# A change to a kernel

A Trainium2 kernel in Tile. Each change is traced through the code before it is run; then its result is given, and at the end why.

## The inputs

From the reference program:

~~~python
D_MODEL = 1024
BATCH = 1
SEQ = 512
DEPTH = 1
CHUNK = 64
EPS = 1e-6
A_HEADS = 8
A_DK = 128
A_DV = 256
CONV_W = 4
B_HEADS = 4
B_DK = 256
B_DV = 512
ROPE_BASE = 10000.0
D_FF = 4 * D_MODEL
A_QK = A_HEADS * A_DK
A_V = A_HEADS * A_DV
B_QK = B_HEADS * B_DK
B_V = B_HEADS * B_DV
IN_SIZES = (A_QK, A_QK, A_V, A_V, A_HEADS, A_HEADS, B_QK, B_QK, B_V, B_V, D_MODEL, D_MODEL)
D_IN = sum(IN_SIZES)
kernel_name = "hybrid_gdn_retention_sandwich_block"
_drawn_inputs = setup_inputs
def setup_inputs(seed: int = 0) -> dict:
    key = jax.random.key(seed)
    ks = jax.random.split(key, 16)
    L = DEPTH
    def nrm(k, shape, fan_in):
        return jax.random.normal(k, shape, jnp.float32) * fan_in ** -0.5
    def gain(k, shape):
        return 1.0 + 0.05 * jax.random.normal(k, shape, jnp.float32)
    x = jax.random.normal(ks[0], (BATCH, SEQ, D_MODEL), jnp.float32)
    dt = jnp.exp(jax.random.uniform(ks[8], (L, A_HEADS), jnp.float32,
                                    minval=math.log(1e-3), maxval=math.log(1e-1)))
    dt_bias = dt + jnp.log(-jnp.expm1(-dt))
    a_log = jnp.log(jax.random.uniform(ks[9], (L, A_HEADS), jnp.float32, minval=1.0, maxval=16.0))
    return {
        "x": x,
        "norm_mix_pre": gain(ks[1], (L, D_MODEL)),
        "norm_mix_post": gain(ks[2], (L, D_MODEL)),
        "norm_mlp_pre": gain(ks[3], (L, D_MODEL)),
        "norm_mlp_post": gain(ks[4], (L, D_MODEL)),
        "w_in": nrm(ks[5], (L, D_MODEL, D_IN), D_MODEL),
        "conv_a": nrm(ks[6], (L, CONV_W, 2 * A_QK + A_V), CONV_W),
        "a_log": a_log,
        "dt_bias": dt_bias,
        "norm_a": gain(ks[7], (L, A_DV)),
        "norm_b": gain(ks[10], (L, B_V)),
        "w_br_a": nrm(ks[11], (L, A_V, D_MODEL), A_V),
        "w_br_b": nrm(ks[12], (L, B_V, D_MODEL), B_V),
        "w_out": nrm(ks[13], (L, D_MODEL, D_MODEL), D_MODEL),
        "w_up": nrm(ks[14], (L, D_MODEL, D_FF), D_MODEL),
        "w_down": nrm(ks[15], (L, D_FF, D_MODEL), D_FF),
    }
def setup_inputs(seed=0):
    import zlib
    import numpy as np
    out = dict(_drawn_inputs(seed))
    spreads = {}
    factors = {}
    for name, (base, spread) in spreads.items():
        noise = np.random.default_rng([zlib.crc32(name.encode()), seed]).standard_normal(out[name].shape)
        drawn = base * np.exp(spread * noise) if base else spread * noise
        out[name] = __import__('jax').numpy.asarray(drawn.astype(out[name].dtype))
    for name, factor in factors.items():
        out[name] = (out[name] * factor).astype(out[name].dtype)
    return out
~~~

## The kernel

This version passes the check below. Parts that the changes do not touch are left out, as marked.

~~~python
import itertools
from contextlib import ExitStack
import numpy as np
import concourse.bass as bass
import concourse.tile as tile
from concourse import mybir
from concourse._compat import with_exitstack
F32 = mybir.dt.float32
F32R = mybir.dt.float32r
I32 = mybir.dt.int32
BF16 = mybir.dt.bfloat16
AF = mybir.ActivationFunctionType
ALU = mybir.AluOpType
PSUM = bass.MemoryType.PSUM
DRAM = bass.MemoryType.DRAM
P = 128
T = 512
D = 1024
EPS = 1e-6
OFF_QA, OFF_KA, OFF_VA, OFF_ZA = 0, 1024, 2048, 4096
OFF_BA = 6144
OFF_QB, OFF_KB, OFF_VB, OFF_GB = 6160, 7184, 8208, 10256
OFF_GA, OFF_GBR = 12304, 13328
DFF = 4096
# ... lines 25 to 35 left out
    same = (s // 64) == (t // 64)
# ... lines 37 to 49 left out
def hybrid_block_kernel(ctx: ExitStack, tc: tile.TileContext, a: dict, out: bass.AP):
# ... lines 51 to 55 left out
    cp = ctx.enter_context(tc.tile_pool(name="cp", bufs=1))
    ring = ctx.enter_context(tc.tile_pool(name="ring", bufs=3))
# ... lines 58 to 61 left out
    act = ctx.enter_context(tc.tile_pool(name="act", bufs=2))
    sm = ctx.enter_context(tc.tile_pool(name="sm", bufs=2))
    seen, passed = (sm.tile([1, 80], F32, tag=f"mark{i}", name="mark", bufs=1) for i in range(2))
    psm = ctx.enter_context(tc.tile_pool(name="psm", bufs=4, space=PSUM))
    psx = ctx.enter_context(tc.tile_pool(name="psx", bufs=4, space=PSUM))
    dr = ctx.enter_context(tc.tile_pool(name="dr", bufs=2, space=DRAM))
    def mm3(ps, lhs, rhs, first, last):
        lh, ll = lhs
        rh, rl = rhs
        nc.tensor.matmul(ps, lh, rh, start=first, stop=False)
        nc.tensor.matmul(ps, lh, rl, start=False, stop=False)
        nc.tensor.matmul(ps, ll, rh, start=False, stop=last)
    def weights(src, k0, nk, c0, ncols, keep=None, paced=True):
# ... lines 75 to 77 left out
        raw = pool.tile([P, 1024], F32, tag=tag, name="raw", bufs=2)
# ... lines 79 to 81 left out
        )
        copies, adds = trickle.pop(0) if paced and i >= 13 and trickle else ([], [])
        with tc.issue_after(load.ins):
            for copy in copies:
                copy()
        wts = split_weights(raw, n, nk, keep, 200 if i >= 6 else 0)
        for pair in adds:
            k = next(marks)
# ... lines 90 to 94 left out
    def accumulate(dst, src):
        tc.keep_in_program_order(nc.gpsimd.dma_start(dst, src, accum_op=ALU.add))
    def split_weights(raw, n, nk, keep=None, ahead=200):
        if keep is None:
            hi = ring.tile([P, 1024], F32R, tag="whi", name="whi")
            lo = ring.tile([P, 1024], F32R, tag="wlo", name="wlo")
        else:
            hi, lo = keep
        with tc.high_priority(ahead):
# ... lines 104 to 109 left out
    class BlockSums:
        def __init__(self, src, c1, c2, tag, krow0=0):
            def block(kh, c):
                rows = slice((krow0 + 4 * kh) * P, (krow0 + 4 * kh + 4) * P)
                return src[rows, c : c + 512].rearrange("(k p) c -> p k c", p=P)
            self.w12, self.first = block(0, c2), [block(0, c1), block(0, c1), block(1, c2), block(1, c1)]
            self.t = [dr.tile([P, 4, 512], F32, tag=f"{tag}{i}", name="sums", bufs=1) for i in range(4)]
        def copies(self):
            def copy(i, k):
                nc.sync.dma_start(self.t[i][:, k : k + 2, :], self.first[i][:, k : k + 2, :])
            return [lambda i=i, k=k: copy(i, k) for i in (2, 1, 3, 0) for k in (0, 2)]
        def adds(self):
            for i, k in itertools.product((2, 0, 1, 3), (0, 2)):
                src = (self.w12, self.t[2], self.w12, self.t[1])[i]
                yield self.t[i][:, k : k + 2, :], src[:, k : k + 2, :]
        def weights(self, i, ks, keep=None):
            return block_weights(self.t[i - 1][:, 2 * ks : 2 * ks + 2, :], keep)
    def block_weights(block, keep=None):
        n = next(loads)
        pool, tag = raw_pools[n % len(raw_pools)]
        raw = pool.tile([P, 1024], F32, tag=tag, name="raw", bufs=2)
        nc.sync.dma_start(raw.rearrange("p (k c) -> p k c", k=2), block)
        return split_weights(raw, 1024, 2, keep)
    def seven(src, c1, c2, sums, product, temp, out, krow0=0):
        def bank(pool):
            if pool is psx:
                return [psx.tile([P, T], F32, tag="dl", name="dl", bufs=3) for _ in range(2)]
            return [psm.tile([P, T], F32, tag="mm", name="mm") for _ in range(2)]
        def plain(pss, x, kh, c, first):
            for ks in range(2):
                product(pss, x, ks, weights(src, krow0 + 4 * kh + 2 * ks, 2, c, 512, paced=False), first)
        def summed(pss, x, i, first):
            for ks in range(2):
                product(pss, x, ks, sums.weights(i, ks), first)
# ... lines 144 to 168 left out
    def seven_rows(src, c1, c2, sums, product, temp, acc, done, keeps, krow0):
        def bank(pool, tag, bufs):
            return [pool.tile([P, T], F32, tag=tag, name=tag, bufs=bufs) for _ in range(2)]
        def plain(pss, x, kh, c, first):
            for ks in range(2):
                product(pss, x, ks, weights(src, krow0 + 4 * kh + 2 * ks, 2, c, 512, paced=False), first)
        def summed(pss, x, i, first):
            for ks in range(2):
                product(pss, x, ks, sums.weights(i, ks), first)
        def row_by_row(pss, x, i, first, then):
            wts = [sums.weights(i, ks, next(keeps)) for ks in range(2)]
            for t in range(2):
                for ks in range(2):
                    product(pss, x, ks, wts[ks], first, [t])
                then(t)
        def add(th, ch, u, op, rows=range(2)):
            for t in rows:
                dst = acc(2 * th + t, ch)
                nc.vector.tensor_tensor(dst, dst, u[t], op)
# ... lines 188 to 212 left out
        def right(t):
            with tc.high_priority(400):
                add(1, 1, d, ALU.subtract, [t])
        def left(t):
            with tc.high_priority(100):
                add(1, 0, d, ALU.add, [t])
            done(2 + t, (1, 0))
# ... lines 220 to 240 left out
    def feature_major(src, xs, c0, ncols, kts, krow0=0, paced=True):
        nf = ncols // P
        pss = [psm.tile([P, xs[0].shape[2]], F32, tag="mm", name="mm") for _ in range(nf)]
        step = 1024 // ncols
        for k0 in range(0, kts, step):
            wh, wl = weights(src, krow0 + k0, step, c0, ncols, paced=paced)
            for f in range(nf):
                fs = slice(f * P, (f + 1) * P)
                for kk in range(step):
                    kt = k0 + kk
                    mm3(
                        pss[f],
                        (wh[:, kk, fs], wl[:, kk, fs]),
                        (xs[0][:, kt, :], xs[1][:, kt, :]),
                        kt == 0,
                        kt == kts - 1,
                    )
        return pss
    def token_major(src, lhs, c0, kts, krow0=0):
        pss = [psm.tile([P, T], F32, tag="mm", name="mm") for _ in range(4)]
# ... lines 261 to 274 left out
    def x_tile(kt):
        return [x[:, kt, :] for x in xs]
    def rsqrt(xv, n, name):
        yi = sm.tile([P, n], I32, tag=f"rs_i{n}", name="rs_i")
        y = sm.tile([P, n], F32, tag=f"rs_{name}", name="rs_y")
        t = sm.tile([P, n], F32, tag=f"rs_t{n}", name="rs_t")
        nc.vector.tensor_scalar(yi, xv.bitcast(I32), 1, None, ALU.logical_shift_right)
        nc.vector.tensor_scalar(y.bitcast(I32), yi, -1, 1597463007, ALU.mult, ALU.add)
        for _ in range(3):
            nc.vector.scalar_tensor_tensor(t, y, -0.5, y, ALU.mult, ALU.mult)
            nc.vector.tensor_tensor(t, t, xv, ALU.mult)
            nc.vector.scalar_tensor_tensor(y, t, 1.5, y, ALU.add, ALU.mult)
        return y
    def split_from(ps, hi, lo, scale):
        done = nc.scalar.activation(hi, ps, AF.Copy, scale=scale)
        nc.vector.scalar_tensor_tensor(lo, ps, scale, hi, ALU.mult, ALU.subtract)
        return done
    cmat = cp.tile([P, 3 * P], F32, name="cmat")
    ident, tri = cmat[:, 0:P], cmat[:, P : 2 * P]
    ab = cp.tile([P, 16], F32, name="ab")
    ones = cp.tile([P, P], F32, name="ones")
    nc.vector.memset(ones, 1.0)
    later = cp.tile([P, P], F32R, name="later")
    vecs = cp.tile([P, 18], F32, name="vecs")
    convw = cp.tile([P, P], F32, name="convw")
    na, nb = vecs[:, 0:2], vecs[:, 2:18]
    def transpose(ps, src):
        nc.tensor.transpose(ps, src, ident)
    xs = [act.tile([P, 8, T], F32R, tag="actT", name="actT") for _ in range(2)]
    acc = cp.tile([P, 8, T], F32, name="acc")
    eg = cp.tile([P, 4, 8], F32, name="eg")
    neg_eg = cp.tile([P, 4, 8], F32, name="neg_eg")
    egl = cp.tile([P, 4, 8], F32, name="egl")
    beta = cp.tile([P, 4, 8], F32, name="beta")
    ghi = cp.tile([P, 4, 8], F32, name="ghi")
    glo = cp.tile([P, 4, 8], F32, name="glo")
    def root(v):
        n = v.shape[1]
        y = sm.tile([P, n], F32, tag=f"nr_y{n}", name="nr_y")
        nc.scalar.activation(y, v, AF.Sqrt)
        nc.vector.reciprocal(y, y)
        t = sm.tile([P, n], F32, tag=f"nr_t{n}", name="nr_t")
        nc.vector.scalar_tensor_tensor(t, y, -0.5, y, ALU.mult, ALU.mult)
        nc.vector.tensor_tensor(t, t, v, ALU.mult)
        nc.vector.scalar_tensor_tensor(y, t, 1.5, y, ALU.add, ALU.mult)
        return y
    def rows_to_features(xn, t, dst):
        tt = slice(t * P, (t + 1) * P)
        for half in range(2):
            ps = psx.tile([P, 4, P], F32, tag="dl", name="tr", bufs=3)
            for kk in range(4):
                k = half * 4 + kk
                transpose(ps[:, kk, :], xn[:, k * P : (k + 1) * P])
            ks = slice(half * 4, half * 4 + 4)
            nc.scalar.copy(dst[0][:, ks, tt], ps)
            nc.vector.tensor_tensor(dst[1][:, ks, tt], ps, dst[0][:, ks, tt], ALU.subtract)
    with tc.tile_pool(name="xp", bufs=2) as xp:
        one = xp.tile([1, P], F32, name="one", bufs=1)
        nc.vector.memset(one, 1.0)
        warm = xp.tile([P, T], BF16, name="warm", bufs=1)
        nc.vector.memset(warm, 0.0)
        first = xp.tile([1, 1], F32, name="first", bufs=1)
        nc.scalar.activation(first, one[:, 0:1], AF.Sqrt)
        nc.scalar.dma_start(ident, a["c_mat"][:, 0:P])
        wm_in = xp.tile([8, P], F32, name="wm_in", bufs=1)
        nc.scalar.dma_start(wm_in, a["norm_mix_pre"][0].rearrange("(k c) -> k c", c=P))
        pw = psx.tile([P, T], F32, tag="dl", name="dl", bufs=3)
        for _ in range(16):
            nc.tensor.matmul(pw, warm[:, 0:P], warm, start=True, stop=True)
        xts = [xp.tile([P, D], F32, tag="x", name="x", bufs=4) for _ in range(4)]
        wba = xp.tile([P, 8, 16], F32, name="wba", bufs=1)
        def normed(pair):
            for i in range(2):
                x = xts[2 * pair + i]
                junk = xp.tile([P, D], BF16, tag="junk", name="junk")
                v = xp.tile([P, 1], F32, tag="xv", name="xv")
# ... lines 351 to 353 left out
                for half in range(2):
                    xh = x[:, half * 512 : half * 512 + 512]
                    if half and i:
                        done = nc.scalar.activation(xh, xh, AF.Copy, scale=y)
                    else:
                        nc.vector.tensor_scalar(xh, xh, y, None, ALU.mult)
            return done
        def key_weights(k2):
            return weights(w_in, 2 * k2, 2, OFF_KA, 512)
        def load_rows(pair):
            for t in (2 * pair, 2 * pair + 1):
                nc.sync.dma_start(xts[t], x_d[t * P : (t + 1) * P, :])
# ... lines 366 to 368 left out
        vecs_in = xp.tile([P, P], F32, name="vecs_in")
# ... lines 370 to 372 left out
        conv_in = xp.tile([P, P], F32, name="conv_in")
# ... lines 374 to 376 left out
        wcol = xp.tile([P, 8], F32, name="wcol", bufs=1)
        pv = psx.tile([P, 4, P], F32, tag="dl", name="tr", bufs=3)
        nc.tensor.transpose(pv[:, 0, 0:8], wm_in, ident[0:8, 0:8])
        nc.vector.tensor_copy(wcol, pv[:, 0, 0:8])
        pba = psx.tile([P, 4, P], F32, tag="tr", name="pba", bufs=1).rearrange("p c n -> p (c n)")[0:32, :]
        pk0 = [psm.tile([P, T], F32, tag="mm", name="mm") for _ in range(4)]
        def token_features(pair):
            tt = slice(2 * pair * P, (2 * pair + 2) * P)
            done = []
            for k2 in range(4):
                ps = psx.tile([P, 2, 256], F32, tag="dl", name="tr", bufs=3)
# ... lines 388 to 395 left out
        def beta_decay(pair):
            tt = slice(256 * pair, 256 * pair + 256)
            for kt in range(8):
                for i in range(2):
                    nc.tensor.matmul(
                        pba[:, tt], wba2[:, kt, :], xs[i][:, kt, tt],
                        start=pair + kt + i == 0, stop=kt + i == 8, skip_group_check=pair == 1,
                    )
        def first_keys(k2, wts, pairs):
            for f, pair, kk in itertools.product(range(4), pairs, range(2)):
                tt = slice(256 * pair, 256 * pair + 256)
                fs = slice(f * P, (f + 1) * P)
                kt = 2 * k2 + kk
                for i in range(3):
                    nc.tensor.matmul(
                        pk0[f][:, tt], wts[i // 2][:, kk, fs], xs[i % 2][:, kt, tt],
                        start=pair + kt + i == 0, stop=kt + i == 9, skip_group_check=pair == 1,
                    )
# ... lines 414 to 419 left out
        wba2 = xp.tile([P, 8, 32], F32R, name="wba2", bufs=1)
# ... lines 421 to 426 left out
        pv = psx.tile([P, 4, P], F32, tag="dl", name="tr", bufs=3)
# ... lines 428 to 437 left out
        baT = xp.tile([32, T], F32, tag="baT", name="baT")
        nc.scalar.copy(baT, pba)
        pb = psx.tile([P, 4, P], F32, tag="dl", name="tr", bufs=3)
        for c in range(4):
            nc.tensor.transpose(pb[:, c, 0:32], baT[:, c * P : (c + 1) * P], ident[0:32, 0:32])
        ba = xp.tile([P, 4, 16], F32, tag="ba", name="ba")
# ... lines 444 to 448 left out
        z = xp.tile([P, 4, 8], F32, tag="sp_z", name="sp_z")
        dt_b = ab[:, 8:16].unsqueeze(1).to_broadcast([P, 4, 8])
        nc.vector.tensor_tensor(z, ba[:, :, 8:16], dt_b, ALU.add)
        e = xp.tile([P, 4, 8], F32, tag="sp_e", name="sp_e")
        nc.vector.scalar_tensor_tensor(e, z, -1.0, z, ALU.mult, ALU.max)
        nc.scalar.activation(e, e, AF.Exp, scale=-1.0)
        u = xp.tile([P, 4, 8], F32, tag="sp_u", name="sp_u")
        nc.vector.tensor_scalar(u, e, 1.0, None, ALU.add)
        lnu = xp.tile([P, 4, 8], F32, tag="sp_l", name="sp_l")
        nc.scalar.activation(lnu, u, AF.Ln)
        um1 = xp.tile([P, 4, 8], F32, tag="sp_m", name="sp_m")
# ... lines 460 to 464 left out
        ea = xp.tile([P, 8], F32, tag="sp_a", name="sp_a")
        tc.keep_in_program_order(nc.scalar.activation(ea, ab[:, 0:8], AF.Exp))
        g = xp.tile([P, 4, 8], F32, tag="sp_g", name="sp_g")
# ... lines 468 to 470 left out
        ghr = xp.tile([P, 4, 8], F32R, tag="sp_h", name="sp_h")
# ... lines 472 to 474 left out
        pg = psx.tile([P, 4, P], F32, tag="tr", name="tr", bufs=1)
# ... lines 476 to 484 left out
    def silu_rows(pss, zz):
        for t in range(4):
            th = zz[:, t, :]
            nc.scalar.activation(th, pss[t], AF.Tanh, scale=0.5)
            nc.vector.scalar_tensor_tensor(th, th, 1.0, pss[t], ALU.add, ALU.mult)
    def gate_rows(zz, o_t):
        for t in range(4):
            for ap, rs, cs in o_t(t):
                nc.vector.scalar_tensor_tensor(ap, ap, rs, zz[:, t, cs], ALU.mult, ALU.mult)
    def gated_features(o_t, norms):
        og = [act.tile([P, 4, T], F32R, tag="og", name="og") for _ in range(2)]
        for f in range(4):
            ps = psx.tile([P, 4, P], F32, tag="tr", name="tr", bufs=1)
            for t in range(4):
                transpose(ps[:, t, :], o_t.feature(t, f))
            split_from(ps.rearrange("p t c -> p (t c)"), og[0][:, f, :], og[1][:, f, :], norms(f))
        return og
    def branch_partial(w, og, krow0, paced=True):
        for half in range(2):
            yield half, feature_major(w, og, half * 512, 512, 4, krow0, paced)
    class Rows:
        def __init__(self, rows, feature):
            self.rows, self.feature = rows, feature
        def __call__(self, t):
            return self.rows(t)
    def conv_silu(ps, ch, dst, pool):
        raw = padded[next(convs) % 2]
        y = pool.tile([P, T], F32, tag="c_y", name="c_y", bufs=2)
        th = raw[:, 3 : T + 3]
        nc.scalar.copy(raw[:, 3 : T + 3], ps)
        def tap(j):
            return convw[:, j * 32 + ch : j * 32 + ch + 1]
# ... lines 517 to 524 left out
    def to_tokens(src):
        pt = psx.tile([P, 4, P], F32, tag="tr", name="tr", bufs=1)
        for c in range(4):
            transpose(pt[:, c, :], src[:, c * P : (c + 1) * P])
        return pt
    def sum_squares(pt, dst, junk):
        for c in range(4):
            nc.scalar.activation(junk[:, 0:P], pt[:, c, :], AF.Square, accum_out=dst[:, c : c + 1])
    def decays(h, pool, tag="dt", bufs=1):
        pd = psx.tile([P, T], F32, tag="dl", name="dl", bufs=3)
        for src in (ghi, glo):
            tg = pool.tile([P, 4, P], F32R, tag="tg", name="tg", bufs=2)
            for c in range(4):
                nc.scalar.activation(tg[:, c, :], tri, AF.Copy, scale=src[:, c, h : h + 1])
            nc.tensor.matmul(pd, later, tg.rearrange("p c n -> p (c n)"), start=src is ghi, stop=src is glo)
        dt = pool.tile([P, 4, P], F32, tag=tag, name="dt", bufs=bufs)
        nc.scalar.activation(dt, pd.rearrange("p (c n) -> p c n", c=4), AF.Exp)
        return dt
    def ya_partial(g2, og):
        for half, pss in branch_partial(w_br[0], og, 4 * g2, g2 < 3):
            for f in range(4):
                dst = acc[:, half * 4 + f, :]
                if g2 == 0:
                    nc.scalar.copy(dst, pss[f])
                else:
                    added = nc.vector.tensor_tensor(dst, dst, pss[f], ALU.add)
        return added if g2 else None
    with tc.tile_pool(name="pa", bufs=1) as pa:
        kf = pa.tile([P, 8, T], F32, name="kf")
        kd = pa.tile([P, 32, P], F32, name="kd")
        rt = pa.tile([P, 32, P], F32, name="rt")
        rinv = pa.tile([P, 32], F32, name="rinv")
        br = pa.tile([P, 32], F32, name="br")
        mt = acc.rearrange("p k t -> p (k t)").rearrange("p (n c) -> p n c", c=P)
        nc.gpsimd.memset(rt, 0.0)
        dt_d = dr.tile([8, P, 4, P], F32, tag="dt", name="dt_d", bufs=1)
        def keys(g4, pool, pss=None):
            ssk = pool.tile([P, 16], F32, tag="ssk", name="ssk")
            ns = slice(16 * g4, 16 * g4 + 16)
            pss = pss or feature_major(w_in, xs, OFF_KA + g4 * 512, 512, 8)
            for i in range(4):
                h = 4 * g4 + i
                conv_silu(pss[i], 8 + h, kf[:, h, :], pool)
                pt = to_tokens(kf[:, h, :])
                junk = pool.tile([P, 256], BF16, tag="junk", name="junk")
                sum_squares(pt, ssk[:, 4 * i : 4 * i + 4], junk)
                nc.scalar.copy(kd[:, 4 * h : 4 * h + 4, :], pt)
            nc.vector.tensor_scalar(ssk, ssk, EPS, None, ALU.add)
            r = rsqrt(ssk, 16, "k")
            beta_g = beta[:, :, 4 * g4 : 4 * g4 + 4].transpose([0, 2, 1])
            nc.vector.tensor_tensor(
                br[:, ns].rearrange("p (h c) -> p h c", h=4), beta_g, r.rearrange("p (h c) -> p h c", h=4), ALU.mult
            )
            nc.vector.tensor_tensor(br[:, ns], br[:, ns], r, ALU.mult)
            nc.vector.tensor_tensor(rinv[:, ns], r, ssk, ALU.mult)
            for i in range(4):
                h = 4 * g4 + i
                dt = decays(h, pool, "st", 2)
                pk = psx.tile([P, 4, P], F32, tag="dl", name="dl", bufs=3)
                for c in range(4):
                    kc = kf[:, h, c * P : (c + 1) * P]
                    nc.tensor.matmul(pk[:, c, :], kc, kc, start=True, stop=True)
                for c in range(4):
                    n = 4 * h + c
                    nc.vector.scalar_tensor_tensor(
                        mt[:, n, :], pk[:, c, :], br[:, n : n + 1], dt[:, c, :], ALU.mult, ALU.mult
                    )
                k4 = kd[:, 4 * h : 4 * h + 4, :]
                nc.vector.tensor_tensor(k4, k4, dt[:, :, P - 1 : P].to_broadcast([P, 4, P]), ALU.mult)
                nc.scalar.dma_start(dt_d[h], dt)
        def base_inverse(pool):
            scr_m, scr_r, scr_t = (dr.tile([4, 32, 1024], F32, tag=f"scr{i}", name="scr", bufs=1) for i in range(3))
            for b in range(4):
                bs = slice(32 * b, 32 * b + 32)
                nc.gpsimd.dma_start(scr_m[b].rearrange("n (m c) -> m n c", m=32), mt[bs, :, bs])
            mrb = act.tile([P, 2, 1024], F32, tag="og", name="mrb")
            mb, rb = mrb[:, 0, :], mrb[:, 1, :]
            nc.gpsimd.memset(rb, 0.0)
            nc.gpsimd.memset(rb[:, 0:1024:33], 1.0)
            nc.gpsimd.dma_start(mb, scr_m.rearrange("b n e -> (b n) e"))
            tmp = pool.tile([P, 256], F32, tag="vn", name="tmp")
            mb3 = mb.rearrange("p (m c) -> p m c", m=32)
            rb3 = rb.rearrange("p (c i) -> p c i", c=32)
            for j in range(31):
                nr, ni = 31 - j, j + 1
                t3 = tmp[:, : nr * ni].rearrange("p (c i) -> p c i", c=nr)
                nc.vector.tensor_tensor(
                    t3,
                    mb3[:, j, j + 1 : 32].unsqueeze(2).to_broadcast([P, nr, ni]),
                    rb3[:, j, 0:ni].unsqueeze(1).to_broadcast([P, nr, ni]),
                    ALU.mult,
                )
                nc.vector.tensor_tensor(rb3[:, j + 1 : 32, 0:ni], rb3[:, j + 1 : 32, 0:ni], t3, ALU.subtract)
            nc.vector.tensor_copy(mb3, rb3.transpose([0, 2, 1]))
            nc.gpsimd.dma_start(scr_t.rearrange("b n e -> (b n) e"), mb)
            nc.gpsimd.dma_start(scr_r.rearrange("b n e -> (b n) e"), rb)
            for b in range(4):
                bs = slice(32 * b, 32 * b + 32)
                nc.gpsimd.dma_start(rt[bs, :, bs], scr_t[b].rearrange("n (m c) -> m n c", m=32))
            return scr_r
        def double_blocks(pool, scr_r, m0):
            rn = pool.tile([P, 8, 64], F32, tag="qf", name="rn", bufs=2)
            nc.gpsimd.memset(rn, 0.0)
            for b in range(3):
                bs = slice(32 * b, 32 * b + 32)
                cs = slice(32 * (b % 2), 32 * (b % 2) + 32)
                nc.gpsimd.dma_start(
                    rn[bs, :, cs], scr_r[b, m0 : m0 + 8].rearrange("n (m c) -> m n c", m=32)
                )
            def bank(w):
                ps = psx.tile([P, T], F32, tag="dl", name="dl", bufs=3)
                return ps[:, : 8 * w].rearrange("p (n c) -> p n c", n=8)
            pairs = [(slice(b, b + 32), slice(b + 32, b + 64)) for b in (0, 64)]
            ns = slice(m0, m0 + 8)
            y = pool.tile([P, 8, 64], F32, tag="dt", name="y")
            p1 = bank(32)
            for n in range(8):
                for lo, hi in pairs:
                    nc.tensor.matmul(p1[hi, n, :], mt[lo, m0 + n, hi], rn[lo, n, 0:32], start=True, stop=True)
            for lo, hi in pairs:
                nc.vector.tensor_copy(y[hi, :, 0:32], p1[hi])
            p2 = bank(32)
            mid = slice(32, 64)
            for n in range(8):
                for lo, hi in pairs:
                    nc.tensor.matmul(p2[lo, n, :], y[hi, n, 0:32], rt[hi, m0 + n, hi], start=True, stop=True)
                nc.tensor.matmul(p2[mid, n, :], rt[mid, m0 + n, mid], y[mid, n, 0:32], start=True, stop=True)
            for lo, hi in pairs:
                nc.vector.tensor_scalar(rt[lo, ns, hi], p2[lo], -1.0, None, ALU.mult)
            hi = slice(32, 64)
            nc.vector.tensor_scalar(rn[hi, :, 0:32], p2[hi], -1.0, None, ALU.mult)
            lo, hi = slice(0, 64), slice(64, 128)
            p3 = bank(64)
            for n in range(8):
                nc.tensor.matmul(p3[hi, n, :], mt[lo, m0 + n, hi], rn[lo, n, :], start=True, stop=True)
            nc.vector.tensor_copy(y[hi], p3[hi])
            p4 = bank(64)
            for n in range(8):
                nc.tensor.matmul(p4[lo, n, :], y[hi, n, :], rt[hi, m0 + n, hi], start=True, stop=True)
            nc.vector.tensor_scalar(rt[lo, ns, hi], p4[lo], -1.0, None, ALU.mult)
        def values_queries(g2, pool):
            h0 = 2 * g2
            vt = pool.tile([P, 2, 4, 256], F32, tag="vt", name="vt", bufs=2)
            pss = feature_major(w_in, xs, OFF_VA + h0 * 256, 512, 8)
            for f in range(4):
                hh, half = f // 2, f % 2
                pt = to_tokens(conv_silu(pss[f], 16 + 2 * h0 + f, None, pool))
                nc.vector.tensor_tensor(
                    vt[:, hh, :, half * P : (half + 1) * P],
                    pt,
                    rinv[:, 4 * (h0 + hh) : 4 * (h0 + hh) + 4].unsqueeze(2).to_broadcast([P, 4, P]),
                    ALU.mult,
                )
            qf = pool.tile([P, 2, T], F32, tag="qf", name="qf", bufs=2)
            at = pool.tile([P, 8, P], F32, tag="at", name="at")
            ssq = pool.tile([P, 8], F32, tag="ssq", name="ssq", bufs=2)
            pss = feature_major(w_in, xs, OFF_QA + h0 * P, 256, 8)
            for hh in range(2):
                h = h0 + hh
                conv_silu(pss[hh], h, qf[:, hh, :], pool)
                junk = pool.tile([P, 256], BF16, tag="junk", name="junk")
                sum_squares(to_tokens(qf[:, hh, :]), ssq[:, 4 * hh : 4 * hh + 4], junk)
                dt = pool.tile([P, 4, P], F32, tag="dt", name="dt")
                nc.gpsimd.dma_start(dt, dt_d[h])
                pk = psx.tile([P, 4, P], F32, tag="dl", name="dl", bufs=3)
                for c in range(4):
                    cs = slice(c * P, (c + 1) * P)
                    nc.tensor.matmul(pk[:, c, :], kf[:, h, cs], qf[:, hh, cs], start=True, stop=True)
                nc.vector.tensor_tensor(at[:, 4 * hh : 4 * hh + 4, :], pk, dt, ALU.mult)
            nc.gpsimd.affine_select(
                at, at, pattern=[[0, 8], [1, P]], compare_op=ALU.is_ge, fill=0.0, base=0, channel_multiplier=-1
            )
            nc.vector.tensor_scalar(ssq, ssq, EPS, None, ALU.add)
            rq = pool.tile([P, 8], F32, tag="rq", name="rq", bufs=2)
            nc.vector.tensor_scalar(rq, rsqrt(ssq, 8, "q"), float(P) ** -0.5, None, ALU.mult)
            return vt, qf, at, rq
        def recurrence(g2, vq, pool):
            vt, qf, at, rq = vq
            h0 = 2 * g2
            sso = pool.tile([P, 8], F32, tag="sso", name="sso")
            state = None
            def bank():
                return psx.tile([P, 2, 256], F32, tag="dl", name="dl", bufs=3)
            for c in range(4):
                cs = slice(c * P, (c + 1) * P)
                nn = [4 * (h0 + hh) + c for hh in range(2)]
                vx = vt[:, :, c, :]
                if c:
                    ks = bank()
                    for hh in range(2):
                        nc.tensor.matmul(ks[:, hh, :], kf[:, h0 + hh, cs], state[:, hh, :], start=True, stop=True)
                    for hh in range(2):
                        nc.vector.scalar_tensor_tensor(
                            vx[:, hh, :], ks[:, hh, :], neg_eg[:, c, h0 + hh : h0 + hh + 1], vx[:, hh, :],
                            ALU.mult, ALU.add,
                        )
# ... lines 721 to 723 left out
                vn = pool.tile([P, 2, 256], F32, tag="vn", name="vn")
# ... lines 725 to 727 left out
                if c < 3:
# ... lines 729 to 731 left out
                    state = pool.tile([P, 2, 256], F32, tag="st", name="st", bufs=2)
                    if c:
                        for hh in range(2):
                            nc.vector.scalar_tensor_tensor(
                                state[:, hh, :], prev[:, hh, :], egl[:, c, h0 + hh : h0 + hh + 1], pc[:, hh, :],
                                ALU.mult, ALU.add,
                            )
                    else:
                        nc.vector.tensor_copy(state, pc)
                if c:
                    qs = bank()
                    for hh in range(2):
                        nc.tensor.matmul(qs[:, hh, :], qf[:, hh, cs], prev[:, hh, :], start=True, stop=True)
                    for hh in range(2):
                        nc.scalar.activation(
                            vx[:, hh, :], qs[:, hh, :], AF.Copy, scale=eg[:, c, h0 + hh : h0 + hh + 1]
                        )
                po = bank()
                for hh in range(2):
                    nc.tensor.matmul(po[:, hh, :], at[:, 4 * hh + c, :], vn[:, hh, :], start=True, stop=True)
                if c:
                    nc.vector.tensor_tensor(vx, vx, po, ALU.add)
                else:
                    nc.vector.tensor_copy(vx, po)
                for hh in range(2):
                    junk = sm.tile([P, 416], BF16, tag="junk", name="junk", bufs=1)[:, :256]
# ... lines 758 to 760 left out
            v = pool.tile([P, 8], F32, tag="ov", name="ov")
# ... lines 762 to 764 left out
            rstd = pool.tile([P, 8], F32, tag="rstd", name="rstd", bufs=2)
            nc.vector.scalar_tensor_tensor(rstd, rsqrt(v, 8, "o"), 0.5, rq, ALU.mult, ALU.mult)
            return Rows(
                lambda t: [
                    (vt[:, hh, t, :], rstd[:, hh * 4 + t : hh * 4 + t + 1], slice(hh * 256, hh * 256 + 256))
                    for hh in range(2)
                ],
                lambda t, f: vt[:, f // 2, t, (f % 2) * P : (f % 2 + 1) * P],
            )
        def gate_values(g2, pool):
            pss = token_major(w_in, x_tile, OFF_ZA + g2 * 512, 8)
            zz = pool.tile([P, 4, T], F32, tag="zz", name="zz")
            silu_rows(pss, zz)
            return zz
        vg_sums = [BlockSums(w_in, OFF_VB + h * 512, OFF_GB + h * 512, f"vg{h}") for h in range(4)]
        copies = [copy for sums in vg_sums for copy in sums.copies()]
        adds = [pair for sums in vg_sums for pair in sums.adds()]
        trickle.extend(([copy], []) for copy in copies[:10])
        trickle.extend((copies[k : k + 2], []) for k in range(10, 32, 2))
        trickle.append(([], []))
        trickle.extend(([], [pair]) for pair in adds[:24])
        with tc.tile_pool(name="pa2", bufs=1) as pa2:
            padded = [pa2.tile([P, T + 27], F32, name=f"c_raw{i}") for i in range(2)]
            convs = itertools.count()
            for raw in padded:
                nc.gpsimd.memset(raw[:, 0:3], 0.0)
            keys(0, pa2, pk0)
            keys(1, pa2)
            scr = base_inverse(pa2)
            vq = values_queries(0, pa2)
            zz = gate_values(0, pa2)
            double_blocks(pa2, scr, 0)
            og = None
            for g2 in range(4):
                rows = recurrence(g2, vq, pa2)
                if g2 == 0:
                    double_blocks(pa2, scr, 8)
                if g2 < 3:
                    vq = values_queries(g2 + 1, pa2)
                if g2 == 1:
                    double_blocks(pa2, scr, 16)
                    double_blocks(pa2, scr, 24)
                if g2:
                    zz = gate_values(g2, pa2)
                gate_rows(zz, rows)
                if g2:
                    ya_partial(g2 - 1, og)
                og = gated_features(rows, lambda f: na[:, f % 2 : f % 2 + 1])
        prev = og
    with tc.tile_pool(name="pb", bufs=1) as pb_:
        rope = pb_.tile([P, 2, T], F32, name="rope")
        nc.gpsimd.dma_start(rope, a["c_rope"])
        cos, sin = rope[:, 0, :], rope[:, 1, :]
        accb = acc
        down_sums = [BlockSums(w_down, 0, 512, f"dn{g}", 8 * g) for g in range(4)]
        assert not trickle
        copies, pairs = [sums.copies() for sums in down_sums], [list(sums.adds()) for sums in down_sums]
        trickle.extend(([copy], [pair]) for copy, pair in zip(copies[0], adds[24:]))
        for pair, copy in zip(pairs[0], copies[1]):
            trickle.extend([([], [pair]), ([copy], [])])
        trickle.extend(([], [pair]) for pair in pairs[1])
        trickle.extend(([copy], []) for copy in copies[2][:2])
        trickle.extend(([], []) for _ in range(8))
# ... lines 828 to 831 left out
        ya_d = dr.tile([P, 8, T], F32, tag="ya", name="ya_d", bufs=1)
        def tmp(name):
            return pb_.tile([P, T], F32, tag="tm", name=name, bufs=8)
        def quarter(kh, th):
            return [x[:, 4 * kh : 4 * kh + 4, 256 * th : 256 * th + 256] for x in xs]
        quarters = {"11": quarter(0, 0), "12": quarter(1, 0), "22": quarter(1, 1)}
        def feature_sums():
            full = [pb_.tile([P, 2, 4, 256], F32, tag=f"vr{i}", name="full") for i in range(2)]
# ... lines 840 to 847 left out
            for i, a in enumerate((a22, a11, a21, a12)):
                s = pb_.tile([P, 2, 4, 256], F32R, tag=f"xs{i}", name="xsum")
# ... lines 850 to 852 left out
        def values_and_gates(sums, c1, c2, g, out1, out2):
            def out(th, ch, ps, u=None, op=None):
                for t in range(2):
                    row = 2 * th + t
                    if ch:
                        nc.vector.tensor_tensor(g[:, row, :], ps[t], u[t], op)
                        out2(row)
                    elif u is None:
                        out1(row, ps[t])
                    else:
                        nc.vector.tensor_tensor(u[t], ps[t], u[t], op)
                        out1(row, u[t])
            seven(w_in, c1, c2, sums, row_product(quarters), lambda name: [tmp(name) for _ in range(2)], out)
        def rotary(pss, dst):
            r = [tmp("ro") for _ in range(4)]
            nc.vector.tensor_tensor(r[0], pss[0], cos, ALU.mult)
            nc.vector.tensor_tensor(r[2], pss[0], sin, ALU.mult)
            nc.vector.tensor_tensor(r[1], pss[1], sin, ALU.mult)
            nc.vector.tensor_tensor(r[3], pss[1], cos, ALU.mult)
            nc.vector.tensor_tensor(r[0], r[0], r[1], ALU.subtract)
            nc.vector.tensor_tensor(r[2], r[2], r[3], ALU.add)
            for i in range(2):
                nc.scalar.copy(dst[0][:, i, :], r[2 * i])
                nc.vector.tensor_tensor(dst[1][:, i, :], r[2 * i], dst[0][:, i, :], ALU.subtract)
        def scores(h, between=lambda: None):
            dec = pb_.tile([P, T], F32, tag="dec", name="dec")
            nc.gpsimd.dma_start(dec, a["c_decay"][h])
            qs, ks = (pb_.tile([P, 2, 2, T], F32R, tag=nm, name=nm) for nm in ("qr", "kr"))
# ... lines 881 to 885 left out
            for i in range(4):
                t0 = min(i * P, 256)
                n = T - t0
                ps = psx.tile([P, T], F32, tag="dl", name="dl", bufs=3)
# ... lines 890 to 900 left out
                sh, sl = (pb_.tile([P, n2], F32R, tag=f"s{i}{j}", name="s") for j in range(2))
# ... lines 902 to 905 left out
        def outputs(h, scs):
            vs = [pb_.tile([P, 4, T], F32R, tag=f"vr{i}", name="vr") for i in range(2)]
            gs = pb_.tile([P, 4, T], F32, tag="kr", name="gs")
            def value(t, p):
                nc.scalar.copy(vs[0][:, t, :], p)
                nc.vector.tensor_tensor(vs[1][:, t, :], p, vs[0][:, t, :], ALU.subtract)
            def gate(t):
                g = gs[:, t, :]
                th = tmp("g_t")
                nc.scalar.activation(th, g, AF.Tanh, scale=0.5)
                nc.vector.scalar_tensor_tensor(g, th, 1.0, g, ALU.add, ALU.mult)
            values_and_gates(vg_sums[h], OFF_VB + h * 512, OFF_GB + h * 512, gs, value, gate)
            o = pb_.tile([P, 4, T], F32, tag="qr", name="o")
            ss = pb_.tile([P, 4], F32, tag="oss", name="oss")
            for j in range(4):
                ps = psx.tile([P, T], F32, tag="dl", name="dl", bufs=3)
# ... lines 922 to 932 left out
            v = pb_.tile([P, 4], F32, tag="ov", name="ov")
            nc.vector.tensor_scalar(v, ss, 1.0 / 512, EPS, ALU.mult, ALU.add)
            rstd = pb_.tile([P, 4], F32, tag="rstd", name="rstd")
# ... lines 936 to 941 left out
        def gate_product(off, half):
            return feature_major(w_in, xs, off + half * 512, 512, 8)
        turned = [prev]
        def turn(h, rows):
            turned[0] = gated_features(rows, lambda f: nb[:, 4 * h + f : 4 * h + f + 1])
        for h in range(4):
            scs = scores(h, (lambda: turn(h - 1, rows)) if h else (lambda: None))
            prev = turned[0]
            if h == 0:
                with tc.issue_after(ya_partial(3, prev).ins):
                    feature_sums()
                for half in range(2):
# ... lines 954 to 959 left out
                    nc.gpsimd.dma_start(ya_d[:, half * 4 : half * 4 + 4, :], acc[:, half * 4 : half * 4 + 4, :])
            else:
                for half, pss in branch_partial(w_br[1], prev, 4 * (h - 1)):
                    for f in range(4):
                        dst = accb[:, half * 4 + f, :]
                        if h == 1:
                            nc.scalar.copy(dst, pss[f])
                        else:
                            nc.vector.tensor_tensor(dst, dst, pss[f], ALU.add)
            if h == 0:
# ... lines 970 to 973 left out
        for half in range(2):
            ya.append(pb_.tile([P, 4, T], F32, tag=f"xs{2 + half}", name="ya"))
            nc.gpsimd.dma_start(ya[half], ya_d[:, half * 4 : half * 4 + 4, :])
        for half in range(2):
# ... lines 978 to 981 left out
            tbt = pb_.tile([P, 4, T], F32, tag=f"xs{half}", name="tb")
# ... lines 983 to 990 left out
        mix = [act.tile([P, 8, T], F32R, tag="actT", name="actT") for _ in range(2)]
# ... lines 992 to 1000 left out
    with tc.tile_pool(name="pm", bufs=1) as pm:
        def broadcast_row(vec, tag):
            w = pm.tile([P, D], F32, tag=tag, name=tag)
            nc.gpsimd.dma_start(w, vec.partition_broadcast(P))
            return w
        def features(tag):
            w = pm.tile([P, 2, 4, 256], F32R, tag=tag, name="fsum")
            return [w[:, 0], w[:, 1]]
# ... lines 1009 to 1011 left out
        x2_d = dr.tile([4, P, D], F32, tag="x2", name="x2_d", bufs=1)
        hn = [pm.tile([P, 8, T], F32R, tag=f"hn{i}", name="hn") for i in range(2)]
        def row_tiles(src, lhs, krow0, keeps, done):
            kept = {}
            for tiles in ((0, 1), (2,), (3,)):
                pss = [[psm.tile([P, T], F32, tag="mm", name="mm") for _ in range(2)] for _ in tiles]
                def product(i, half, kt):
                    wh, wl = kept[kt]
                    xh, xl = lhs(kt)
                    tt = slice(tiles[i] * P, (tiles[i] + 1) * P)
                    hs = slice(half * 512, half * 512 + 512)
                    mm3(pss[i][half], (xh[:, tt], xl[:, tt]), (wh[:, 0, hs], wl[:, 0, hs]), kt == 0, kt == 7)
                if len(tiles) == 2:
                    for kt in range(8):
# ... lines 1026 to 1028 left out
                        for i in range(2):
                            for half in range(2):
                                product(i, half, kt)
                else:
                    for half in range(2):
                        for kt in range(8):
# ... lines 1035 to 1038 left out
        def norm_halves(parts, order=(0, 1)):
            ss = sm.tile([P, 2], F32, tag="nh_s", name="nh_s")
            v = sm.tile([P, 2], F32, tag="nh_v", name="nh_v")
            for half in order:
                p, then = parts[half]
                junk = pm.tile([P, 512], BF16, tag="junk", name="junk", bufs=2)
                nc.scalar.activation(junk, p, AF.Square, accum_out=ss[:, half : half + 1])
                then(half)
            s1, s2 = (ss[:, half : half + 1] for half in order)
            nc.vector.tensor_scalar(v[:, 0:1], s1, 1.0 / D, EPS, ALU.mult, ALU.add)
            nc.vector.scalar_tensor_tensor(v[:, 1:2], s2, 1.0 / D, v[:, 0:1], ALU.mult, ALU.add)
            return root(v[:, 1:2])
        def add_normed(x, parts, w, fw, order=(0, 1)):
            def weigh(half):
                nc.vector.tensor_tensor(fw[:, hss[half]], parts[half], w[:, hss[half]], ALU.mult)
            y = norm_halves([(p, weigh) for p in parts], order)
            for half in range(2):
                xh = x[:, hss[half]]
                nc.vector.scalar_tensor_tensor(xh, fw[:, hss[half]], y, xh, ALU.mult, ALU.add)
        for t in range(4):
            nc.gpsimd.dma_start(x2[:, t, :], x_d[t * P : (t + 1) * P, :])
        def keep_pair(w):
            w = w.rearrange("p k t -> p (k t)")
            return w[:, 0:1024], w[:, 1024:2048]
        keeps = [None] * 3
        keeps += [keep_pair(act.tile([P, 4, T], F32R, tag="og", name="keep")) for _ in range(2)]
        keeps += [keep_pair(pm.tile([P, 4, T], F32R, tag=f"fs{i}", name="keep")) for i in range(3)]
        def mix_done(t, ps):
            xn = pm.tile([P, D], F32, tag="ym", name="fw", bufs=2)
            add_normed(x2[:, t, :], ps, wpost, xn)
            y = norm_halves([(x2[:, t, hs], lambda half: None) for hs in hss])
            for half in range(2):
                hs = hss[half]
                nc.vector.scalar_tensor_tensor(xn[:, hs], x2[:, t, hs], y, wmlp[:, hs], ALU.mult, ALU.mult)
            rows_to_features(xn, t, hn)
            nc.gpsimd.dma_start(x2_d[t], x2[:, t, :])
# ... lines 1075 to 1083 left out
        def ff_up(grp):
            fr = [pm.tile([P, 4, T], F32, tag=f"fr{half}", name="fr") for half in range(2)]
            q11 = act.tile([P, 2, 4, 256], F32R, tag="og", name="q11")
            q1 = act.tile([P, 2, 4, T], F32R, tag="actT", name="q1")
            for half in range(2):
                c0 = grp * 1024 + half * 512
                for tt in [slice(0, 256), slice(256, 512)] if grp + half == 0 else [slice(0, T)]:
                    pss = feature_major(w_up, [h[:, :, tt] for h in hn], c0, 512, 8)
                    for f in range(4):
# ... lines 1093 to 1095 left out
                        if half:
                            hi, lo, src = q1[:, 0, f, :], q1[:, 1, f, :], r
                        elif tt.start == 0:
                            hi, lo, src = q11[:, 0, f, :], q11[:, 1, f, :], fr[0][:, f, 0:256]
                        else:
                            continue
                        nc.scalar.copy(hi, src)
# ... lines 1103 to 1109 left out
        def ff_sums(fr, quarters):
            a11, a21 = fr[0][:, :, 0:256], fr[0][:, :, 256:512]
            a12, a22 = fr[1][:, :, 0:256], fr[1][:, :, 256:512]
            nc.vector.tensor_tensor(a22, a21, a22, ALU.subtract)
            nc.vector.tensor_tensor(a21, a11, a21, ALU.subtract)
            nc.vector.tensor_tensor(a11, a22, a11, ALU.subtract)
            nc.vector.tensor_tensor(a12, a12, a11, ALU.add)
            for i, x in ((1, a11), (0, a22), (2, a21), (3, a12)):
                s = features(f"fs{i}")
                nc.scalar.copy(s[0], x)
                nc.vector.tensor_tensor(s[1], x, s[0], ALU.subtract)
                quarters[f"s{i + 1}"] = s
        def pair_of(name):
            pair = pm.tile([P, 2, T], F32, tag="ym", name=name, bufs=2)
            return [pair[:, i, :] for i in range(2)]
        def ff_down(grp, quarters):
            def out(th, ch, ps, u=None, op=None):
                for t in range(2):
                    dst = facc[:, 2 * th + t, hss[ch]]
                    if grp == 0:
                        if u is None:
                            nc.scalar.copy(dst, ps[t])
                        else:
                            nc.vector.tensor_tensor(dst, ps[t], u[t], op)
                    else:
                        nc.vector.tensor_tensor(dst, dst, ps[t], ALU.add)
                        if u is not None:
                            nc.vector.tensor_tensor(dst, dst, u[t], op)
# ... lines 1138 to 1145 left out
        xr = pm.tile([P, 4, D], F32, tag="hn0", name="xr")
        fws = act.tile([P, 2, D], F32, tag="og", name="fws")
        spare = pm.tile([P, 8, T], F32R, tag="hn1", name="keep")
        spare = [spare[:, 4 * i : 4 * i + 4, :] for i in range(2)]
        spare += [pm.tile([P, 4, T], F32R, tag=f"fr{i}", name="keep") for i in range(2)]
        for t in range(4):
            nc.gpsimd.dma_start(xr[:, t, :], x2_d[t])
        def ff_done(t, order):
            add_normed(xr[:, t, :], [facc[:, t, hs] for hs in hss], wpost, fws[:, t % 2, :], order)
            for half in range(2):
                eng = nc.scalar if half else nc.sync
                eng.dma_start(out[0, t * P : (t + 1) * P, hss[half]], xr[:, t, hss[half]])
        seven_rows(
# ... lines 1159 to 1162 left out
_INS = [
# ... lines 1164 to 1166 left out
def kernel(**inputs):
# ... lines 1168 to 1173 left out
    for name, v in given.items():
        arrays[f"in_{name}_dram"] = v
        aps[name] = nc.dram_tensor(
            f"in_{name}_dram", v.shape, mybir.dt.from_np(v.dtype), kind="ExternalInput"
        ).ap()
    out = nc.dram_tensor("out_0_dram", (1, T, D), F32, kind="ExternalOutput").ap()
# ... lines 1180 to 1184 left out
~~~

## The check

Each version is built for the chip and then run in the instruction-level simulator with its race detector on. The run must end, and the outputs must be finite and agree with the reference within bounds. A version can fail by a data race, a semaphore race, a deadlock, NaN or inf, wrong values, a read of memory that it has not written, or a refusal by the build. The simulator fills memory that was never written with NaN and refuses most reads of bytes that still belong to an earlier tile. Tile gives a tile its slot at its first write; tiles of one tag take their slots in the order in which the code first writes them, while other ready work may be reordered; a deadlock over slots is found when the kernel is built.

## Change 1, to the kernel above

~~~diff
--- before.py
+++ after.py
@@ -623,7 +623,7 @@
                 nc.gpsimd.dma_start(rt[bs, :, bs], scr_t[b].rearrange("n (m c) -> m n c", m=32))
             return scr_r
         def double_blocks(pool, scr_r, m0):
-            rn = pool.tile([P, 8, 64], F32, tag="qf", name="rn", bufs=2)
+            rn = pool.tile([P, 8, 64], F32, tag="tg", name="rn", bufs=2)
             nc.gpsimd.memset(rn, 0.0)
             for b in range(3):
                 bs = slice(32 * b, 32 * b + 32)
@@ -793,15 +793,17 @@
             scr = base_inverse(pa2)
             vq = values_queries(0, pa2)
             zz = gate_values(0, pa2)
+            later_vq = values_queries(1, pa2)
             double_blocks(pa2, scr, 0)
             og = None
             for g2 in range(4):
                 rows = recurrence(g2, vq, pa2)
                 if g2 == 0:
                     double_blocks(pa2, scr, 8)
-                if g2 < 3:
+                    vq = later_vq
+                elif g2 < 3:
                     vq = values_queries(g2 + 1, pa2)
-                if g2 == 1:
+                if g2 == 0:
                     double_blocks(pa2, scr, 16)
                     double_blocks(pa2, scr, 24)
                 if g2:
~~~

### Trace

1. The diff, hunk by hunk.
 - `double_blocks`: `rn` moves from tag "qf" to tag "tg" in pa2, bufs=2, shape [P, 8, 64] F32.
 - Main sequence: `later_vq = values_queries(1, pa2)` is now traced after `gate_values(0)` and before `double_blocks(pa2, scr, 0)` and `recurrence(0)`. In pa2 it allocates tiles of tags vt, qf, at, ssq, rq, c_y, junk, dt, and in PSUM of tags mm, tr, dl.
 - Loop: g2=0 takes `vq = later_vq`; g2=1 and g2=2 call `values_queries(g2 + 1)`.
 - `double_blocks` for 16 and 24 moves from g2=1 to g2=0.

2. Tag "tg". The other user is `decays`: `[P, 4, P]` F32R, 4*128*4 = 2048 B, bufs=2. `rn` is 8*64*4 = 2048 B, bufs=2. Size and count agree, so the slots do not grow. The `tg` tiles end with the matmul in `decays`, called from `keys`, which precedes all doublings. Each `rn` is zeroed by `nc.gpsimd.memset(rn, 0.0)` before its DMAs and its F32 matmul reads, as before. This closes.

3. Tag "qf", bufs=2, is now used by queries only: qf(0), qf(1), qf(2), qf(3). qf(2) is written at g2=1 after `recurrence(0)`, the last reader of qf(0). "vt" follows the same count, though vt(0) is also read by `gate_rows` and `gated_features` of trip 0, both traced before the call at g2=1. rq and ssq have bufs=2. These close.

4. Does order of the weight stream change? `values_queries(1)` still follows `gate_values(0)` and precedes `values_queries(2)`, and none of the `double_blocks` calls loads weights. The sequence of loads and of `trickle.pop(0)` is unchanged, so `assert not trickle` sees the same count.

5. Doublings 16 and 24 at g2=0: they read `mt`, an alias of `acc`, and `acc` is first overwritten by `ya_partial(0, og)` at g2=1, traced later. They read scr_r, complete since `base_inverse`. They touch n = 16..31, heads 4 to 7, used only from g2=2. Data order is sound.

6. Tag "at": `at = pool.tile([P, 8, P], F32, tag="at", name="at")` has no bufs, and pa2 has bufs=1. One slot. at(0) is read by `nc.tensor.matmul(po[:, hh, :], at[:, 4 * hh + c, :], ...)` in `recurrence(0)` for c = 0..3. at(1) is first written by `nc.vector.tensor_tensor(at[:, 4 * hh : 4 * hh + 4, :], pk, dt, ALU.mult)` with hh=0, now traced ahead of that recurrence. Could the scheduler simply run `recurrence(0)` ahead of this write? Other ready work may move, so one single-slot tag alone does not settle it. What `recurrence(0)` needs must be followed.

7. Tag "dt" is also single-slot in pa2. In code order its tiles are dt(vq0, hh0), dt(vq0, hh1), dt(vq1, hh0), dt(vq1, hh1), then `y = pool.tile([P, 8, 64], F32, tag="dt", name="y")` of `double_blocks(0)`. dt(vq1, hh0) is filled by `nc.gpsimd.dma_start(dt, dt_d[h])` and its only reader is the multiply that writes at(1). So it keeps the slot until at(1) has one. dt(vq1, hh1) waits behind it, and `y` behind that.

8. Tag "dl" on psx, bufs=3. In code order: pk(vq1, hh0), pk(vq1, hh1), p1, p2, p3, p4 of doubling 0, then the banks of `recurrence(0)`. pk(hh0) is held until the blocked multiply. p1's matmuls can run at best, but its drain `nc.vector.tensor_copy(y[hi, :, 0:32], p1[hi])` needs `y`. p2's first write is a matmul on `y[hi, n, 0:32]`, so it cannot occur before `y` exists. The `po` bank at c=0 of `recurrence(0)` is a later tile of the same tag, so it cannot be first written before p2.

9. The cycle: at(1) waits for at(0) to be released; at(0) waits for the `po` matmuls; `po` waits for p2 in the order of "dl"; p2 waits for `y`; `y` waits for dt(vq1, hh0), whose only reader is the write of at(1). Every link is a printed line. The left-out lines 721 to 727 hold the production of `vn`, and are not needed to close the cycle. Reordering cannot break it, since same-tag first writes keep code order.

10. Was the loop absent before? Earlier, `double_blocks(0)` and all of `recurrence(0)` were traced ahead of `values_queries(1)`, so `y` followed only the dt tiles of vq(0), whose multiply had a free "at" slot. That path has no backward edge. The moved call creates it.

11. Weighing: tag sizes, the weight stream, `mt` and the doublings hold. The one fault is the circular wait over the single slots "at" and "dt" together with the order of "dl". It holds on every schedule and is met while the kernel is built, before any value is computed. The forecast is a deadlock over slots.

Verdict before the run: it deadlocks (chance of passing: 4 in 100).

### Result

The version deadlocked.

~~~text
DeadlockException: Deadlock detected!
Tile rn_2257 (needed by I-2258, InstMemset from kernel.py::627) is waiting for a slot of tag 'tg' of pool 'pa2' (bufs=2); all of that tag's slots are held by rn_1987, rn_2184.
Tile dt_1961 (needed by I-1962, InstDMACopy from kernel.py::688) is waiting for a slot of tag 'dt' (without tag= or offset=, a tile's tag is its name) of pool 'pa2' (bufs=1); all of that tag's slots are held by dt_1935.
Tile at_1850 (needed by I-1942, InstTensorTensor from kernel.py::693) is waiting for a slot of tag 'at' (without tag= or offset=, a tile's tag is its name) of pool 'pa2' (bufs=1); all of that tag's slots are held by at_1392.
Tile ov_2545 (needed by I-2546, InstTensorTensor from kernel.py::762) is waiting for a slot of tag 'ov' (without tag= or offset=, a tile's tag is its name) of pool 'pa2' (bufs=1); all of that tag's slots are held by ov_2164.
Tile c_y_2726 (needed by I-2728, InstActivation from kernel.py::517) is waiting for a slot of tag 'c_y' (without tag= or offset=, a tile's tag is its name) of pool 'pa2' (bufs=2); all of that tag's slots are held by c_y_2698, c_y_2712.
Tile mm_2893 (needed by I-2905, InstMatmult from kernel.py::71) is waiting for a slot of tag 'mm' (without tag= or offset=, a tile's tag is its name) of pool 'psm' (bufs=4); all of that tag's slots are held by mm_2568, mm_2569, mm_2757, mm_2758.
Tile whi_2997 (needed by I-2999, InstTensorCopy from kernel.py::104) is waiting for a slot of tag 'whi' (without tag= or offset=, a tile's tag is its name) of pool 'ring' (bufs=3); all of that tag's slots are held by whi_2901, whi_2933, whi_2965.
Tile raw_3076 (needed by I-3077, InstDMACopy from kernel.py::79) is waiting for a slot of tag 'raw' (without tag= or offset=, a tile's tag is its name) of pool 'ring' (bufs=2); all of that tag's slots are held by raw_2993, raw_3046.
If the tiles on a line above must be live at the same time, raise bufs= for their tag or give some of them another tag.
[cut]
~~~

## Trying a fix

Steps 6 to 9 found this: at_1850 (line 693) waits for the one slot held by at_1392, so dt_1935 stays and dt_1961 (line 688) waits. The other lines of the cut message appear to follow. A second home for one of the two "at" tiles is needed.

~~~diff
--- before.py
+++ after.py
@@ -677,5 +677,6 @@
                 )
             qf = pool.tile([P, 2, T], F32, tag="qf", name="qf", bufs=2)
-            at = pool.tile([P, 8, P], F32, tag="at", name="at")
+            at_pool, at_tag = (pool, "at") if g2 else (act, "og")
+            at = at_pool.tile([P, 8, P], F32, tag=at_tag, name="at")
             ssq = pool.tile([P, 8], F32, tag="ssq", name="ssq", bufs=2)
             pss = feature_major(w_in, xs, OFF_QA + h0 * P, 256, 8)
~~~

The first `at` shares `act`'s two "og" slots after `mrb`; the next "og" tiles come from `gated_features`, which needs `recurrence(0)` anyway. The second `at` then has a free slot, so both `dt` tiles drain and `y` follows. The tile is 4096 bytes in an 8192-byte slot, so no space is added. Remaining risk: a dependency in left-out lines, or a hidden fault from the three later doublings. Counts of "vt", "qf", "tg" and "dl" hold in program order. Chance of passing: 86 in 100.

The patched version passed the check.

The run confirms that a second home for one `at` tile ends the deadlock with the whole change kept; the patched version was not run on a chip. The patch cures the fault. It adds no needless order for the "og" tiles of `gated_features`: they need `recurrence(0)` by their data anyway. Raising `bufs` of "at" to 2 would also break the cycle, for 4096 more bytes per partition; no run tried whether that fits.

## Why change 1 failed

The deciding rule, stated in the check, is that a tile gets its slot at its first write and that tiles of one tag are first written in code order. A held slot comes free only when the accesses to its tile are done. Before the change, all of `values_queries(1)` came after `recurrence(0)`, the last reader of the first `at` tile, so its `at` and `dt` tiles did not stand ahead of the `y` of `double_blocks(0)` and the `po` of `recurrence(0)`.

On a chip. The build stops while the instructions are being ordered, so no program exists and nothing reaches a chip.

The trace in hindsight. The forecast was right, by the real cause. Steps 6 to 9 decided it, and they hold. The message confirms the single-slot waits of steps 6 and 7; the part through `y`, `p2` and `po` comes from the code, since the printed message names neither `y` nor a "dl" tile.

The patched version keeps "tg", the hoisted call and the early doublings, and it passes. That bears out steps 2 and 5 for the simulator.

To carry over. When a call that allocates tiles is hoisted ahead of the consumer of the previous tiles, list every tag that it takes whose slots can all be held at that point, a single-slot tag first of all, and follow what that consumer still needs, including same-tag tiles written in between, such as `y` under "dt". Giving one of the two overlapping tiles a slot that is idle over its lifetime can keep the early start.
